# A change to a kernel

A Trainium2 kernel in raw Bass. Each change is traced through the code before it is run; then its result is given, and at the end why.

## The inputs

From the reference program:

~~~python
D_MODEL = 1024
BATCH = 1
SEQ = 512
DEPTH = 1
CHUNK = 64
ATT_HEADS = 8
ATT_KV_HEADS = 2
HEAD_DIM = 64
WINDOW = 128
WIN_CHUNKS = WINDOW // CHUNK
ATT_WIDTH = ATT_HEADS * HEAD_DIM
KV_WIDTH = ATT_KV_HEADS * HEAD_DIM
SSD_INNER = D_MODEL
SSD_HEAD_DIM = 64
SSD_HEADS = SSD_INNER // SSD_HEAD_DIM
SSD_GROUPS = 2
SSD_STATE = 64
CONV_WIDTH = 4
SSD_CONV_DIM = SSD_INNER + 2 * SSD_GROUPS * SSD_STATE
DT_MIN = 0.001
DT_MAX = 0.1
N_EXPERT_GROUPS = 4
EXPERTS_PER_GROUP = 8
N_EXPERTS = N_EXPERT_GROUPS * EXPERTS_PER_GROUP
TOP_K_INNER = 2
D_FF_EXPERT = 256
PLE_DIM = 256
LN_EPS = 1e-5
RMS_EPS = 1e-5
DN_ALPHA = (2 * DEPTH) ** 0.25
DN_BETA = (8 * DEPTH) ** -0.25
NEG_INF = -1e30
IN_PROJ_DIM = ATT_WIDTH + 2 * KV_WIDTH + SSD_INNER + SSD_CONV_DIM + SSD_HEADS + 2 * D_MODEL
kernel_name = 'hybrid_swa_ssd_hmoe_deepnorm'
~~~

The reference program's inputs, by name, type and shape:

~~~text
x: float32 [1, 512, 1024]
p: float32 [1, 1, 512, 256]
ln0_w: float32 [1024]
ln0_b: float32 [1024]
w_in: float32 [1, 1024, 5136]
b_gate: float32 [1, 2, 1024]
conv_w: float32 [1, 4, 1280]
conv_b: float32 [1, 1280]
dt_bias: float32 [1, 16]
a_log: float32 [1, 16]
d_skip: float32 [1, 16]
ssd_norm_w: float32 [1, 1024]
sinks: float32 [1, 8]
w_out_attn: float32 [1, 512, 1024]
w_out_ssd: float32 [1, 1024, 1024]
w_out: float32 [1, 1024, 1024]
ln1_w: float32 [1, 1024]
ln1_b: float32 [1, 1024]
w_router_group: float32 [1, 1024, 4]
b_router_group: float32 [1, 4]
w_router_expert: float32 [1, 1024, 32]
b_router_expert: float32 [1, 32]
w_exp_gate: float32 [1, 4, 8, 1024, 256]
w_exp_up: float32 [1, 4, 8, 1024, 256]
w_exp_down: float32 [1, 4, 8, 256, 1024]
w_ple: float32 [1, 256, 1024]
w_ple_gate: float32 [1, 1024, 1024]
b_ple_gate: float32 [1, 1024]
ln2_w: float32 [1, 1024]
ln2_b: float32 [1, 1024]
~~~

## The kernel

This version passes the check below. Parts that the changes do not touch are left out, as marked.

~~~python
from contextlib import ExitStack
import concourse.bass as bass
from concourse import mybir
ALU = mybir.AluOpType
ACT = mybir.ActivationFunctionType
F32 = mybir.dt.float32
F32R = mybir.dt.float32r
I32 = mybir.dt.int32
U32 = mybir.dt.uint32
AX = mybir.AxisListType
P = 128
D = 1024
S = 512
NT = S // P
KD = D // P
# ... lines 16 to 21 left out
NG, NPG, NE, FF = 4, 8, 32, 256
# ... lines 23 to 27 left out
SLOTS, SLOT = 12, 2048
CAP = 64
EXTRA = 2 * S // CAP - 1
PAIRS = NE // 2
MORE_PAIRS = (EXTRA + 1) // 2
LAST = PAIRS - 1
ROWS = (PAIRS + MORE_PAIRS) * 2 * CAP
ZERO_DMAS = ROWS // P // 2 + 1
PS = 256
# ... lines 37 to 65 left out
SLOT_OF = [seq % 4 for seq in range(PROJ)] + [0, 1, 2, 3, 4, 5, 0, 1, 8, 9]
# ... lines 67 to 71 left out
USED = uses()
FREED = USED[:PROJ - 4] + [USED[q] for q in (16, 17, 18, 19, 18, 19)] + [("pe_ya", KD)] * 2 + [("ys_read", 2), ("ys_read", 4)]
MOE_FREED = ([("pe_mix", 2 * NT)] * 2 + [("pe_ys", KD)] * 6 + [("pe_mix", 2 * NT)] * 2 + [("ys_read", KD)] * 2)
# ... lines 75 to 83 stand in the diff
    units = []
    def unit(key, banks, *free):
        units.append((key, banks, [(sems[n], v) for n, v in free]))
# ... lines 87 to 154 left out
    for kk in range(2):
        unit(("pT", kk), 1, ("pT_read", kk + 1))
    for i in range(NT):
        unit(("h1T", i), 2, ("h1T_read", i + 1))
# ... lines 159 to 170 stand in the diff
            at = key[1]
            continue
        if banks == 2:
# ... lines 174 to 176 left out
        for b in range(at, at + banks):
            for s, v in holder[b]:
                need[s.name] = (s, max(v, need.get(s.name, (s, 0))[1]))
# ... lines 180 to 190 stand in the diff
            return ctx.enter_context(nc.semaphore(name))
        with nc.sbuf_tensor("ring_r", [P, RING], F32R) as ring_r:
            with nc.sbuf_tensor("t_r", [P, 4096], F32R) as t_r:
                pass
            with nc.sbuf_tensor("arena_r", [P, ARENA], F32R) as arena_r:
                pass
        ring_words = ctx.enter_context(nc.sbuf_tensor("ring", [P, RING], F32))
        arena = ctx.enter_context(nc.sbuf_tensor("arena", [P, ARENA], F32))
        place = [0]
# ... lines 200 to 203 left out
        def at(base, n, parts=(0, P)):
            if base < RING:
                return ring_words[parts[0]:parts[0] + parts[1], base:base + n]
            return arena[parts[0]:parts[0] + parts[1], base - RING:base - RING + n]
        def shaped(base, pattern, rounded=False, **k):
            n = 1
            for v in k.values():
                n *= v
            if rounded:
                words = ring_r[:, base:base + n] if base < RING else arena_r[:, base - RING:base - RING + n]
            else:
                words = at(base, n)
            return words.rearrange(pattern, **k)
        R_RING = region(SLOTS * SLOT)
        R_T = region(4096)
        R_DT = region(2 * KD * 16)
        R_H, R_Z = region(4096), region(4096)
        R_X = region(5120)
        R_Y = region(2048)
        R_A = region(7168)
        ring = shaped(R_RING, "p (s k n) -> p s k n", s=SLOTS, k=KD, n=256)
        ringN = shaped(R_RING, "p (s k n) -> p s k n", s=SLOTS, k=2, n=D)
# ... lines 226 to 264 left out
        pT = shaped(R_X + 4096, "p (k t) -> p k t", k=2, t=S)
        pgw = [shaped(r, "p (k n) -> p k n", k=KD, n=PS) for r in (R_A + 3072, R_Y, R_Z, R_Z + SLOT)]
        wple = shaped(R_X + 2048, "p (k n) -> p k n", k=2, n=D)
        pgt = shaped(R_A + 6144, "p (b t) -> p b t", b=4, t=PS)
        h1_words = shaped(R_Z, "p (i n) -> p i n", i=NT, n=D)
        base = shaped(R_H, "p (i n) -> p i n", i=NT, n=D)
        h1 = shaped(R_Z, "p (i k n) -> p i k n", i=NT, k=KD, n=P)
        h1T = shaped(R_T, "p (i k t) -> p i k t", i=NT, k=KD, t=P)
        h1_again = shaped(R_Z, "p (i k n) -> p i k n", i=NT, k=KD, n=P)
        w_ln2, b_ln2 = at(R_T, D), at(R_T + D, D)
# ... lines 275 to 284 stand in the diff
        ident, upper, ones, upstrict = (at(region(P), P) for _ in range(4))
        par_rows = at(R_A, P, (0, 74))
        par = at(region(74), 74)
# ... lines 288 to 306 left out
        rv = [at(region(NT), NT) for _ in range(12)]
        iota_e = at(region(NE), NE)
        cnt = [at(R_A + 5888 + NE * j, NE) for j in range(6)]
        ctlf = at(region(EXTRA + 2), EXTRA + 2)
        second_half = shaped(R_A + 5120, "p (i r) -> p i r", i=NT, r=P)
        iota_c = at(R_DT, P)
        rowf = shaped(region(2 * NT), "p (i c) -> p i c", i=NT, c=2)
        mva = shaped(region(2 * NT), "p (i n) -> p i n", i=NT, n=2)
        sums = shaped(region(4 * NT), "p (i n) -> p i n", i=NT, n=4)
        row_id = at(region(PAIRS), PAIRS)
        row_of = at(region(2), 2)
        store_f = at(region(PAIRS), PAIRS)
        info = ctx.enter_context(nc.sbuf_tensor("info", [P, ROWS // P, 2], I32))
# ... lines 320 to 329 stand in the diff
        info_dram = nc.dram_tensor("row_info", [ROWS, 2], I32).ap()
        h1_dram = nc.dram_tensor("h1_rows", [S, D], F32).ap()
        slot_in = [sem(f"slot_in{s}") for s in range(SLOTS)]
# ... lines 333 to 344 left out
        s_consts = sem("consts")
# ... lines 346 to 355 left out
        s_eact_sb = sem("eact_sb")
        s_exp_done = sem("exp_done")
        s_fin_ready = sem("fin_ready")
        s_g_read = sem("g_read")
# ... lines 360 to 365 stand in the diff
        s_h_ready = sem("h_ready")
# ... lines 367 to 376 left out
        s_w_row = sem("w_row")
# ... lines 378 to 384 left out
        s_onehot_ready = sem("onehot_ready")
# ... lines 386 to 402 left out
        s_pe_pl = sem("pe_pl")
        s_pe_pt = sem("pe_pt")
        s_pe_q = sem("pe_q")
        s_pe_rk = sem("pe_rk")
# ... lines 407 to 421 left out
        s_pp_read = sem("pp_read")
# ... lines 423 to 429 stand in the diff
        s_rt_exp = sem("rt_exp")
        s_rt_read = sem("rt_read")
        s_sc_read = sem("sc_read")
        s_seg_read = sem("seg_read")
# ... lines 434 to 436 left out
        s_st_read = sem("st_read")
# ... lines 438 to 444 left out
        s_xT_mm = sem("xT_mm")
        s_xdec_ready = sem("xdec_ready")
        s_xdt_ready = sem("xdt_ready")
        s_xgT_sb = sem("xgT_sb")
        s_xt_read = sem("xt_read")
        s_yT_read = sem("yT_read")
# ... lines 451 to 454 left out
        s_y_mm = sem("y_mm")
        s_y_ready = sem("y_ready")
        s_ya_read = sem("ya_read")
# ... lines 458 to 461 left out
        s_zeroed = sem("zeroed")
# ... lines 463 to 477 stand in the diff
            return flat[:, 0:n]
        loads = stream_order(aps)
        wg = aps["w_exp_gate"].rearrange("l g e d f -> (l g e) d f")
        wu = aps["w_exp_up"].rearrange("l g e d f -> (l g e) d f")
        wd = aps["w_exp_down"].rearrange("l g e f d -> (l g e) f d")
# ... lines 483 to 487 left out
        def arrived(eng, seq):
            eng.wait_ge(slot_in[SLOT_OF[seq]], 16 * landings(SLOT_OF[seq], seq))
# ... lines 490 to 494 left out
        def expert_slot(parity, half, w):
            return 6 * parity + 3 * half + w
# ... lines 497 to 501 left out
        def _(sp):
# ... lines 503 to 506 left out
            for seq, parts in enumerate(loads):
                slot = SLOT_OF[seq]
                if seq >= 4:
                    name, value = FREED[seq - 4]
                    sp.wait_ge(sems[name], value)
                for src, rows, kind, columns in parts:
                    view = (ring if kind == "kn" else ringN)[rows, slot, :, columns]
                    sp.dma_start(view, src).then_inc(slot_in[slot], 16)
                if seq == 3:
# ... lines 516 to 519 left out
                    sp.dma_start(w_rt[:, :, NG:36], aps["w_router_expert"][0].rearrange("(p k) n -> p k n", p=P))\
                        .then_inc(s_wsmall_in, 16)
# ... lines 522 to 569 stand in the diff
                with sp.If(pairs > j):
                    sp.wait_ge(s_y_mm, j + LAST)
                    sp.wait_ge(s_pe_pl, 4 * NT)
                    sp.dma_start(h1_again, h1_dram.rearrange("(i p) (k n) -> p i k n", p=P, k=KD)).then_inc(s_h1_st, 16)
                    for half in range(2):
                        e = sp.value_load(ctl[0:1, bass.ds(j * 2 + half, 1)], min_val=0, max_val=NE - 1)
                        for w, t in ((0, wg), (1, wu)):
                            src = t[bass.ds(e, 1)].rearrange("a (p k) f -> p (a k) f", p=P)
                            slot = expert_slot(0, half, w)
                            sp.dma_start(ring[:, slot], src).then_inc(slot_in[slot], 16)
                        src = wd[bass.ds(e, 1)].rearrange("a (p k) n -> p (a k) n", p=P)
                        slot = expert_slot(0, half, 2)
                        sp.dma_start(ringN[:, slot], src).then_inc(slot_in[slot], 16)
                sp.nop()
        @block.gpsimd
        def _(pool):
            steps = [0]
            def link(ins):
                steps[0] += 1
                ins.then_inc(s_pool_step, 1)
                pool.wait_ge(s_pool_step, steps[0])
# ... lines 591 to 625 left out
            for dst, name in ((dt_bias, "dt_bias"), (a_row, "a_log"), (dskip, "d_skip"), (sink, "sinks"),
                              (rbias[:, 0:NG], "b_router_group"), (rbias[:, NG:36], "b_router_expert")):
                pool.dma_start(dst, aps[name].broadcast_to([P, dst.shape[1]])).then_inc(s_small_in, 16)
# ... lines 629 to 639 left out
            g.iota(iota_c, pattern=[[1, P]], base=0, channel_multiplier=0,
                   allow_small_or_imprecise_dtypes=True).then_inc(s_consts, 1)
            g.iota(row_id, pattern=[[2 * CAP, PAIRS]], base=0, channel_multiplier=1,
# ... lines 643 to 648 stand in the diff
            pool.dma_start(p_in, p_v).then_inc(s_p_in, 16)
# ... lines 650 to 656 stand in the diff
                        out=info_dram, out_offset=bass.IndirectOffsetOnAxis(ap=rowsU[:, 2 * i + c:2 * i + c + 1], axis=0),
                        in_=token_info[:, i, c, :], in_offset=None, bounds_check=ROWS - 1, oob_is_err=False)\
                        .then_inc(s_w_row, 16)
# ... lines 660 to 682 stand in the diff
                pool.wait_ge(s_y_act, p + 1)
                pool.wait_ge(s_y_dve, p + 1)
# ... lines 685 to 690 stand in the diff
            for c in range(2):
                for i in range(NT):
                    if c:
                        pool.wait_ge(y_gath[i], 16)
                    g.indirect_dma_start(
                        out=base[:, i, :], out_offset=None, in_=y_dram,
                        in_offset=bass.IndirectOffsetOnAxis(ap=rowsU[:, 2 * i + c:2 * i + c + 1], axis=0),
                        bounds_check=ROWS - 1, oob_is_err=True, compute_op=ALU.add).then_inc(y_gath[i], 16)
# ... lines 699 to 701 left out
        def _(pe):
            mm, tr = nc.tensor.matmul, nc.tensor.transpose
            def opened(key, n=512, banks=1):
# ... lines 705 to 710 stand in the diff
                o = opened(key, D, 2)
                for b in range(2):
                    t = mm(o[:, 512 * b:512 * b + 512], ones[0:1, :], ln_rows[:, D * j + 512 * b:D * j + 512 * b + 512],
# ... lines 714 to 716 left out
            tr(opened("par")[:, 0:74], par_rows, ident[0:74, 0:74]).then_inc(s_pe_par, 1)
# ... lines 718 to 945 left out
            for i in range(NT):
                pe.wait_ge(s_h1_ready, i + 1)
# ... lines 948 to 956 left out
            pe.wait_ge(s_wsmall_in, 16 * 4)
# ... lines 958 to 991 stand in the diff
                    flat = lambda t, a, b: t[:, a:b, :].rearrange("p i n -> p (i n)")
                    mm(o[:, 0:128], upstrict, flat(rw[0], 0, NT), start=True, stop=False)
# ... lines 994 to 999 stand in the diff
                    t = mm(o, h1_again[:, i, k, :], more_hot[:, i, :], start=(i == 0), stop=(i == NT - 1))
                return t
            def gate_up(former, parity, copied):
# ... lines 1003 to 1011 left out
                t.then_inc(s_gu_mm, 1)
# ... lines 1013 to 1026 left out
            def act_t(p, parity, before, signal):
                pe.wait_ge(s_eact_sb, p + 1)
# ... lines 1029 to 1038 left out
            def combine(rowsT, parity, i, signal):
                b0 = 4 + 2 * ((i + 1) % 2)
# ... lines 1041 to 1073 stand in the diff
                        for k in range(4):
                            t = gathered(psum[:, 2 + 5 * b, k * P:(k + 1) * P], 4 * b + k)
                        t.then_inc(s_xT_mm, 1)
# ... lines 1077 to 1081 left out
                    pe.wait_ge(s_y_act, j + LAST + 1)
                    pe.wait_ge(s_y_dve, j + LAST + 1)
# ... lines 1084 to 1104 left out
        def _(act):
# ... lines 1106 to 1258 left out
            def ple_tanh(n):
                act.wait_ge(s_pg_read, n + 1)
                A(pgt[:, n % 4, :], pgt[:, n % 4, :], ACT.Tanh, scale=0.5).then_inc(s_pg_tanh, 1)
            def rows_copy(p, buf, first):
                for b in range(2):
                    act.wait_ge(s_xT_mm, p * 2 + 1 + b)
                    src = bank(("xf", b)) if first else psum[:, 2 + 5 * b, :]
                    copy(xgT[buf][:, 4 * b:4 * b + 4, :], src.rearrange("p (k t) -> p k t", k=4)).then_inc(s_xgT_sb, 1)
            def hidden_tanh(p, u):
                act.wait_ge(s_gu_mm, p + 1)
                A(eth[:, u % 2, :], psum[:, u % 2, 0:FF], ACT.Tanh, scale=0.5).then_inc(s_tanh_sb, 1)
            def act_copy(turned, u, signal):
                act.wait_ge(*turned)
                copy(eactT[:, u % 2], psum[:, 3, 0:256].rearrange("p (k t) -> p k t", k=2)).then_inc(signal, 1)
# ... lines 1273 to 1275 left out
            def out_copy(made, stores, u, signal):
                act.wait_ge(*made)
# ... lines 1278 to 1300 stand in the diff
                    rows_copy(j + PAIRS, 0, False)
                    hidden_tanh(j + PAIRS, 0)
                    act_copy((s_aT_mm, j + LAST + 1), 0, s_aT_sb)
# ... lines 1304 to 1320 left out
        def _(dve):
            v = nc.vector
            steps, counts = [0], {}
            def link(ins):
                steps[0] += 1
                ins.then_inc(s_dve_step, 1)
                dve.wait_ge(s_dve_step, steps[0])
            def seen(s):
                counts[s.name] = counts.get(s.name, 0) + 1
                return counts[s.name]
# ... lines 1331 to 1664 left out
            dve.wait_ge(s_sel_ready, seen(s_sel_ready))
            dve.wait_ge(s_rt_exp, 2)
            link(v.tensor_reduce(rv[2], gl, AX.X, ALU.add))
            link(v.scalar_tensor_tensor(rv[7], rv[4], 1.0, rv[2], ALU.add, ALU.mult))
# ... lines 1669 to 1674 stand in the diff
                s = n // NT
                dve.wait_ge(s_pe_pl, n + 1)
                v.tensor_tensor(pgt[:, n % 4, :], ple_bank(n)[:, 0:PS], bple[:, PS * s:PS * (s + 1)], ALU.add)\
                    .then_inc(s_pg_read, 1)
                dve.wait_ge(s_pg_read, seen(s_pg_read))
            def ple_out(n):
                s, i = divmod(n, NT)
                dve.wait_ge(s_pg_tanh, n + 1)
                v.scalar_tensor_tensor(pgt[:, n % 4, :], pgt[:, n % 4, :], 1.0, ple_bank(n)[:, PS:2 * PS], ALU.add,
                                       ALU.mult).then_inc(s_pp_read, 1)
                dve.wait_ge(s_pp_read, seen(s_pp_read))
                dve.wait_ge(s_ah1_ready, i + 1)
                hs = slice(PS * s, PS * (s + 1))
                v.scalar_tensor_tensor(base[:, i, hs], pgt[:, n % 4, :], 0.5, base[:, i, hs], ALU.mult, ALU.add)\
# ... lines 1689 to 1713 stand in the diff
                link(v.tensor_copy(csum[1 - a][:, 0:d], csum[a][:, 0:d]))
# ... lines 1715 to 1736 stand in the diff
            pair_of = em[:, 0, 0:MORE_PAIRS]
            link(v.tensor_scalar(pair_of, iota_e[:, 0:MORE_PAIRS], 2.0, csum[:, NE - 1:NE], ALU.mult, ALU.subtract))
            link(v.tensor_scalar(pair_of, pair_of, 0.0, 0.0, ALU.is_lt, ALU.add, accum_out=ctlf[:, EXTRA + 1:EXTRA + 2]))
# ... lines 1740 to 1755 stand in the diff
                by_k = lambda t: t.rearrange("p (n k) -> p n k", k=2)
                e = eact_wide[:, u % 2]
# ... lines 1758 to 1764 stand in the diff
                local = ctlf[:, 0:2 * NT].rearrange("p (i c) -> p i c", c=2)
                v.tensor_scalar(local, rowf, float(offset), None, ALU.add).then_inc(s_weighted, 1)
                dve.wait_ge(s_weighted, former + 1)
                for c, to in enumerate((rows, second_half)):
                    for i in range(NT):
                        ins = v.scalar_tensor_tensor(to[:, i, :], iota_c[:, 0:P], local[:, i, c:c + 1],
                                                     rv[8 + c][:, i:i + 1].broadcast_to([P, P]), ALU.is_equal, ALU.mult)
                ins.then_inc(s_weighted, 1)
# ... lines 1773 to 1779 left out
            def out_half(made, stores, u, signal):
                dve.wait_ge(*made)
# ... lines 1782 to 1797 stand in the diff
                    dve.wait_ge(s_last_rows, 1)
# ... lines 1799 to 1804 stand in the diff
                    dve.wait_ge(s_more_added, j * 4 + 1)
# ... lines 1806 to 1808 left out
                    for c, to in enumerate((more_hot, second_half)):
                        v.tensor_tensor(to, iota_c.unsqueeze(1).broadcast_to([P, NT, P]),
                                        rowf[:, :, c:c + 1].broadcast_to([P, NT, P]), ALU.is_equal).then_inc(s_weighted, 1)
                    dve.wait_ge(s_weighted, j * 5 + 7)
                    v.tensor_tensor(more_hot, more_hot, second_half, ALU.add).then_inc(s_onehot_ready, 1)
                    v.tensor_scalar(rowf, rowf, -float(2 * CAP), None, ALU.add).then_inc(s_weighted, 1)
# ... lines 1815 to 1835 left out
def kernel(**inputs):
# ... lines 1837 to 1842 left out
    for name in _INS:
        a = _np.ascontiguousarray(inputs[name])
        arrays[f"in_{name}_dram"] = a
        aps[name] = nc.dram_tensor(f"in_{name}_dram", a.shape, _mybir.dt.from_np(a.dtype), kind="ExternalInput").ap()
# ... lines 1847 to 1850 left out
~~~

## The check

Each version is built for the chip and then run in the instruction-level simulator with its race detector on. The run must end, and the outputs must be finite and agree with the reference within bounds. A version can fail by a data race, a semaphore race, a deadlock, NaN or inf, wrong values, a read of memory that it has not written, or a refusal by the build. The simulator fills memory that was never written with NaN and refuses most reads of bytes that still belong to an earlier tile. The race detector takes semaphore waits and drains, with what follows from them, as order. Queue order serves between TensorE's matmuls and transposes, except in the row-tile case below; on another engine it does not order a compute instruction's write after an earlier compute instruction's read, whatever the distance. It also counts as data races, when nothing orders them, two engines on one PSUM bank and 32-partition quadrant, reads included; two matmuls from different row tiles of one tiling mode into one bank and quadrant; and two Pool instructions in which different Q7 cores both read or both write the same 16 partitions, the cores being counted from each operand's start partition. A wait on an engine's compute instruction covers its earlier compute instructions. Most reads of SBUF or PSUM bytes last written under another tensor's name are refused, padding included.

## Change 1, to the kernel above

~~~diff
--- before.py
+++ after.py
@@ -75,9 +75,15 @@
 RING = SLOTS * SLOT
 ARENA = 28512
 RANKS_AFTER = 1
-EARLY = 10
-LATE_FROM = 2
+FIRST_AFTER = 2
+EARLY = 5
 NO_TOKEN = 4 * ROWS
+FAR = 4 * ROWS
+LATE = {0: (((5, 1),), ((6, 0),), ((6, 1),)), 1: (((7, 0),), (), ((7, 1),))}
+LATE.update({p: (((6 + p, 0),), ((6 + p, 1),), ()) for p in range(2, 6)})
+LATE.update({p: (((12 + (p - 6) // 2, p % 2),), (), ()) for p in range(6, 14)})
+def ple_done(p, *places):
+    return [n for place in places for n, half in LATE.get(p, ((), (), ()))[place] if half]
 def gate_of(g):
     return g // 4 * 2 + g % 2, g % 4 // 2
 def psum_plan(sems):
@@ -159,12 +165,13 @@
         if i == 1:
             unit("rt", 1, ("rt_read", 1))
     for n in range(EARLY):
-        if n == EARLY - 1:
-            for b in range(2):
-                unit(("xf", b), 1, ("xgT_sb", b + 1))
         unit(("pl", n), 1, ("pp_read", n + 1))
         if n == RANKS_AFTER:
-            unit("rk", 1, ("rk_read", 1))
+            unit("rk", 1, ("rows_ready", 1))
+        if n == FIRST_AFTER:
+            unit("first", 1, ("first_read", 1))
+    for b in range(2):
+        unit(("xf", b), 1, ("xgT_sb", b + 1))
     place, holder, at = {}, [[] for _ in range(8)], 0
     for key, banks, free in units:
         if key[0] == "to":
@@ -180,11 +187,7 @@
             holder[b] = free
         place[key] = (at, list(need.values()))
         at += banks
-    last = {}
-    for b in range(8):
-        for s, v in holder[b]:
-            last[s.name] = (s, max(v, last.get(s.name, (s, 0))[1]))
-    return place, list(last.values())
+    return place, holder
 def block_kernel(nc, aps, out):
     with ExitStack() as ctx:
         def sem(name):
@@ -275,10 +278,11 @@
         eact_wide = shaped(R_X + 1024, "p (b k n) -> p b n k", b=2, k=2, n=P)
         eact = shaped(R_X + 1024, "p (b n) -> p b n", b=2, n=FF)
         eth = shaped(R_X + 1024 + 2 * FF, "p (b n) -> p b n", b=2, n=FF)
-        xg = [shaped(R_A + 3072 + D * b, "p (k n) -> p k n", k=KD, n=P) for b in range(2)]
-        xgT = [shaped(r, "p (k t) -> p k t", k=KD, t=P) for r in (R_X, R_A)]
-        eactT = shaped(R_A + 1024, "p (b k t) -> p b k t", b=2, k=2, t=P)
-        eout = shaped(R_Y, "p (b n) -> p b n", b=2, n=D)
+        xg = shaped(R_A, "p (k n) -> p k n", k=KD, n=P)
+        xgT = [shaped(r, "p (k t) -> p k t", k=KD, t=P) for r in (R_X, R_A + D)]
+        first_hot = [shaped(R_A + D + 512 * c, "p (i r) -> p i r", i=NT, r=P) for c in range(2)]
+        eactT = shaped(R_A + 5632, "p (b k t) -> p b k t", b=2, k=2, t=P)
+        eout = shaped(R_A + 3072, "p (b n) -> p b n", b=2, n=D)
         last_rows, last_rowsT = (shaped(R_X + 4096 + 512 * j, "p (i r) -> p i r", i=NT, r=P) for j in range(2))
         more_rows, more_rowsT = (shaped(R_T + 2048 + 512 * j, "p (i r) -> p i r", i=NT, r=P) for j in range(2))
         more_hot = shaped(R_T + 3072, "p (i r) -> p i r", i=NT, r=P)
@@ -320,10 +324,15 @@
         token_info = ctx.enter_context(nc.sbuf_tensor("token_info", [P, NT, 2, 2], I32))
         w_row = info[:, :, 0].bitcast(F32)
         row_info = info[:, :, :].rearrange("p q a -> p (q a)").bitcast(U32)
-        for c in range(2):
-            rv[8 + c] = token_info[:, :, c, 0].bitcast(F32)
         storeU = ctx.enter_context(nc.sbuf_tensor("storeU", [P, PAIRS], U32))
         rowsU = ctx.enter_context(nc.sbuf_tensor("rowsU", [P, 2 * NT], U32))
+        first_row = at(R_DT + P, NE)
+        above = at(R_DT + P + NE, S // CAP - 1)
+        first_w = at(R_DT + P + NE + 7, 1)
+        tokw = shaped(R_DT + P + NE + 8, "p (i c a) -> p i c a", i=NT, c=2, a=2)
+        for c in range(2):
+            rv[8 + c] = tokw[:, :, c, 0]
+        first_token = ctx.enter_context(nc.sbuf_tensor("first_token", [P, 1], U32))
         ctl = ctx.enter_context(nc.sbuf_tensor("ctl", [P, EXTRA + 2], I32))
         psum = ctx.enter_context(nc.psum_tensor("psum", [P, 8, 512], F32))
         y_dram = nc.dram_tensor("y_rows", [ROWS, D], F32).ap()
@@ -360,6 +369,7 @@
         s_gu_mm = sem("gu_mm")
         s_h1T_read = sem("h1T_read")
         s_h1_ready = sem("h1_ready")
+        s_first_read = sem("first_read")
         s_h1_st = sem("h1_st")
         s_store_ready = sem("store_ready")
         s_hT_read = sem("hT_read")
@@ -423,7 +433,6 @@
         s_prob_ready = sem("prob_ready")
         s_pt_read = sem("pt_read")
         s_q_read = sem("q_read")
-        s_rk_read = sem("rk_read")
         s_roots = sem("roots")
         s_last_normed = sem("last_normed")
         s_rows_ready = sem("rows_ready")
@@ -463,15 +472,15 @@
         sems = {x.name: x for x in (
             s_av_read, s_dtT_read, s_cb_act, s_cb_dve, s_conv_read, s_dt_read, s_g_read, s_h1T_read, s_h_ready, s_hT_read, s_xgT_sb,
             s_kv_read, s_mix_read, s_pT_read, s_par_read, s_pg_read, s_pp_read, s_pt_read, s_q_read,
-            s_rk_read, s_rt_read, s_sc_read, s_seg_read, s_st_read, s_xt_read, s_yT_read, s_ya_read,
+            s_rows_ready, s_first_read, s_rt_read, s_sc_read, s_seg_read, s_st_read, s_xt_read, s_yT_read, s_ya_read,
             s_yd_read, s_yo_read, s_ys_read, s_z_read, s_pe_g, s_pe_kv, s_pe_mix,
             s_pe_q, s_pe_xbc, s_pe_ya, s_pe_ys, s_pe_z)}
         x_in = [sem(f"x_in{i}") for i in range(NT)]
         y_gath = [sem(f"y_gath{i}") for i in range(NT)]
         pgw_in = [sem(f"pgw_in{b}") for b in range(2)]
         y_st = [sem(f"y_st{b}") for b in range(2)]
-        xg_in = [sem(f"xg_in{b}") for b in range(2)]
-        plan, plan_last = psum_plan(sems)
+        s_xg_in = sem("xg_in")
+        plan, holders = psum_plan(sems)
         def bank(key, n=512, banks=1):
             b = plan[key][0]
             flat = psum[:, b:b + banks, :].rearrange("p b n -> p (b n)")
@@ -522,48 +531,43 @@
             w_pg = aps["w_ple_gate"][0].rearrange("(p k) n -> p k n", p=P)
             def gate_slice(s):
                 sp.dma_start(pgw[s], w_pg[:, :, PS * s:PS * (s + 1)]).then_inc(pgw_in[s % 2], 16)
-            def gate_up_weights(p):
+            def weights_in(p, places):
                 for half in range(2):
-                    for w, t in ((0, wg), (1, wu)):
+                    for w, t in ((0, wg), (1, wu), (2, wd)):
+                        if 3 * half + w not in places:
+                            continue
                         slot = expert_slot(p % 2, half, w)
                         if p < 2:
                             name, value = MOE_FREED[slot]
                             sp.wait_ge(sems[name], value)
-                        elif half == w == 0:
-                            sp.wait_ge(s_gu_mm, p - 1)
                         src = t[p * 2 + half].rearrange("(p k) f -> p k f", p=P)
-                        sp.dma_start(ring[:, slot], src).then_inc(slot_in[slot], 16)
-            def down_weights(p):
-                for half in range(2):
-                    slot = expert_slot(p % 2, half, 2)
-                    if p < 2:
-                        name, value = MOE_FREED[slot]
-                        sp.wait_ge(sems[name], value)
-                    elif half == 0:
-                        sp.wait_ge(s_y_mm, p - 1)
-                    src = wd[p * 2 + half].rearrange("(p k) n -> p k n", p=P)
-                    sp.dma_start(ringN[:, slot], src).then_inc(slot_in[slot], 16)
+                        sp.dma_start((ringN if w == 2 else ring)[:, slot], src).then_inc(slot_in[slot], 16)
             sp.wait_ge(s_pe_ya, KD)
             gate_slice(1)
+            weights_in(0, (2, 3, 4, 5))
+            weights_in(1, (0, 1))
             sp.wait_ge(s_ys_read, KD)
             gate_slice(0)
+            weights_in(1, (4, 5))
+            for i in range(NT - 1):
+                sp.wait_ge(s_h1_ready, i + 1)
+                sp.dma_start(h1_dram[i * P:(i + 1) * P], h1_words[:, i, :]).then_inc(s_h1_st, 16)
             sp.wait_ge(s_pe_mix, 2 * NT)
             sp.dma_start(wple, aps["w_ple"][0].rearrange("(k p) n -> p k n", p=P)).then_inc(s_wsmall_in, 16)
-            gate_up_weights(0)
-            down_weights(0)
-            for i in range(NT):
-                sp.wait_ge(s_h1_ready, i + 1)
-                sp.dma_start(h1_dram[i * P:(i + 1) * P], h1_words[:, i, :]).then_inc(s_h1_st, 16)
-            gate_up_weights(1)
+            weights_in(0, (0, 1))
+            sp.wait_ge(s_h1_ready, NT)
+            sp.dma_start(h1_dram[3 * P:4 * P], h1_words[:, 3, :]).then_inc(s_h1_st, 16)
+            weights_in(1, (2, 3))
             sp.wait_ge(s_h1_st, 16 * NT)
             sp.wait_ge(s_ah1_ready, NT)
             sp.wait_ge(s_pe_h1T, NT)
             gate_slice(2)
             gate_slice(3)
-            down_weights(1)
             for p in range(2, PAIRS):
-                gate_up_weights(p)
-                down_weights(p)
+                sp.wait_ge(s_gu_mm, p - 1)
+                weights_in(p, (0, 1, 3, 4))
+                sp.wait_ge(s_y_mm, p - 1)
+                weights_in(p, (2, 5))
             sp.wait_ge(s_ctl_ready, 1)
             pairs = sp.value_load(ctl[0:1, EXTRA + 1:EXTRA + 2], min_val=0, max_val=MORE_PAIRS)
             with sp.Fori(0, MORE_PAIRS) as j:
@@ -643,6 +647,12 @@
                    allow_small_or_imprecise_dtypes=True).then_inc(s_consts, 1)
             for c in range(2):
                 g.iota(token_info[:, :, c, 1], pattern=[[P, NT]], base=0, channel_multiplier=1).then_inc(s_consts, 1)
+                g.iota(tokw[:, :, c, 1], pattern=[[P, NT]], base=0, channel_multiplier=1,
+                       allow_small_or_imprecise_dtypes=True).then_inc(s_consts, 1)
+            g.iota(first_row, pattern=[[CAP, NE]], base=0, channel_multiplier=0,
+                   allow_small_or_imprecise_dtypes=True).then_inc(s_consts, 1)
+            g.iota(above, pattern=[[CAP, S // CAP - 1]], base=CAP, channel_multiplier=0,
+                   allow_small_or_imprecise_dtypes=True).then_inc(s_consts, 1)
             g.iota(row_of, pattern=[[-CAP, 2]], base=0, channel_multiplier=1,
                    allow_small_or_imprecise_dtypes=True).then_inc(s_consts, 1)
             pool.wait_ge(s_pe_yT, NT)
@@ -650,7 +660,17 @@
             pool.wait_ge(s_pe_ys, KD)
             for dst, name, landed in ((A1w, "ln1_w", s_ln_in), (A1b, "ln1_b", s_ln_in), (bple, "b_ple_gate", s_bple_in)):
                 pool.dma_start(dst, aps[name].broadcast_to([P, D])).then_inc(landed, 16)
-            pool.wait_ge(s_rows_ready, 2)
+            def rows_fetched(p):
+                pool.wait_ge(s_xT_mm, 2 * p)
+                tokens = row_info[:, 2 * p + 1:2 * p + 2] if p else first_token[:, :]
+                g.indirect_dma_start(
+                    out=xg.rearrange("p k n -> p (k n)"), out_offset=None, in_=h1_dram,
+                    in_offset=bass.IndirectOffsetOnAxis(ap=tokens, axis=0),
+                    bounds_check=S - 1, oob_is_err=False).then_inc(s_xg_in, 16)
+            pool.wait_ge(s_h1_st, 16 * NT)
+            pool.wait_ge(s_first_read, 1)
+            rows_fetched(0)
+            pool.wait_ge(s_rows_ready, 1)
             for i in range(NT):
                 for c in range(2):
                     g.indirect_dma_start(
@@ -660,23 +680,11 @@
             pool.wait_ge(s_w_row, 16 * 2 * NT)
             pool.dma_start(info[:, :, :], info_dram.rearrange("(q p) a -> p q a", p=P),
                            allow_slow_non_contiguous=True).then_inc(s_w_row, 16)
-            def rows_fetched(p):
-                if p >= 2:
-                    pool.wait_ge(s_xT_mm, 2 * (p - 1))
-                g.indirect_dma_start(
-                    out=xg[p % 2].rearrange("p k n -> p (k n)"), out_offset=None, in_=h1_dram,
-                    in_offset=bass.IndirectOffsetOnAxis(ap=row_info[:, 2 * p + 1:2 * p + 2], axis=0),
-                    bounds_check=S - 1, oob_is_err=False).then_inc(xg_in[p % 2], 16)
-            pool.wait_ge(s_pe_pl, NT)
-            pool.wait_ge(s_h1_st, 16 * NT)
             pool.wait_ge(s_w_row, 16 * 2 * NT + 16)
-            rows_fetched(0)
             rows_fetched(1)
             pool.wait_ge(s_store_ready, 1)
             for p in range(LAST):
-                if p + 2 <= LAST:
-                    rows_fetched(p + 2)
-                else:
+                if p == LAST - 1:
                     pool.wait_ge(s_pe_pl, 4 * NT)
                     for dst, name in ((w_ln2, "ln2_w"), (b_ln2, "ln2_b")):
                         pool.dma_start(dst, aps[name].broadcast_to([P, D])).then_inc(s_ln_in, 16)
@@ -685,6 +693,8 @@
                 g.indirect_dma_start(
                     out=y_dram, out_offset=bass.IndirectOffsetOnAxis(ap=storeU[:, p:p + 1], axis=0), in_=eout[:, p % 2, :],
                     in_offset=None, bounds_check=ROWS - 1, oob_is_err=False).then_inc(y_st[p % 2], 16)
+                if p + 2 <= LAST:
+                    rows_fetched(p + 2)
             for parity in range(2):
                 pool.wait_ge(y_st[parity], 16 * (PAIRS // 2 - parity))
             pool.wait_ge(s_base_ready, 4 * NT)
@@ -705,6 +715,10 @@
                 for s, v in plan[key][1]:
                     pe.wait_ge(s, v)
                 return bank(key, n, banks)
+            def freed(*banks):
+                for b in banks:
+                    for s, v in holders[b]:
+                        pe.wait_ge(s, v)
             pe.wait_ge(s_consts, 4)
             pe.wait_ge(s_ln0_in, 32)
             for j, key in enumerate(("ln0_w", "ln0_b")):
@@ -958,34 +972,38 @@
             pe.wait_ge(s_pT_read, 2)
             def ple_bank(n):
                 return bank(("pl", n)) if n < EARLY else psum[:, 6, :]
-            def ple_gate(n, ks):
+            def ple_half(n, half):
                 s, i = divmod(n, NT)
-                pe.wait_ge(pgw_in[s % 2], 16 * (s // 2 + 1))
-                for k in ks:
+                if half == 0:
+                    pe.wait_ge(pgw_in[s % 2], 16 * (s // 2 + 1))
+                    if n == EARLY:
+                        freed(6)
+                    elif n > EARLY:
+                        pe.wait_ge(s_pp_read, n)
+                for k in range(4 * half, 4 * half + 4):
                     mm(ple_bank(n)[:, 0:PS], h1T[:, i, k, :], pgw[s][:, k, :], start=(k == 0), stop=(k == KD - 1))
-            def ple_in(n):
-                s, i = divmod(n, NT)
-                for k in range(2):
-                    t = mm(ple_bank(n)[:, PS:2 * PS], pT[:, k, i * P:(i + 1) * P], wple[:, k, PS * s:PS * (s + 1)],
-                           start=(k == 0), stop=(k == 1))
-                t.then_inc(s_pe_pl, 1)
-            def rows_turned_in(p, first):
-                pe.wait_ge(xg_in[p % 2], 16 * (p // 2 + 1))
+                if half:
+                    for k in range(2):
+                        t = mm(ple_bank(n)[:, PS:2 * PS], pT[:, k, i * P:(i + 1) * P], wple[:, k, PS * s:PS * (s + 1)],
+                               start=(k == 0), stop=(k == 1))
+                    t.then_inc(s_pe_pl, 1)
+            def rows_turned_in(p):
+                pe.wait_ge(s_xg_in, 16 * p + 16)
                 for b in range(2):
-                    if first:
+                    if p == 0:
                         o = opened(("xf", b))
                     else:
                         pe.wait_ge(s_xgT_sb, 2 * p - 1 + b)
+                        if p == 1:
+                            freed(2 + 5 * b)
                         o = psum[:, 2 + 5 * b, :]
                     for k in range(4):
-                        t = tr(o[:, k * P:(k + 1) * P], xg[p % 2][:, 4 * b + k, :], ident)
+                        t = tr(o[:, k * P:(k + 1) * P], xg[:, 4 * b + k, :], ident)
                     t.then_inc(s_xT_mm, 1)
             for n in range(EARLY):
-                if n == EARLY - 1:
-                    rows_turned_in(0, True)
                 opened(("pl", n))
-                ple_gate(n, range(KD))
-                ple_in(n)
+                ple_half(n, 0)
+                ple_half(n, 1)
                 if n == RANKS_AFTER:
                     pe.wait_ge(s_sel_ready, 1)
                     o = opened("rk", 160)
@@ -994,6 +1012,15 @@
                     mm(o[:, 32:128], ones, flat(upto, 0, NT - 1), start=False, stop=True)
                     t = mm(o[:, 128:160], ones, flat(upto, NT - 1, NT), start=True, stop=True)
                     t.then_inc(s_pe_rk, 1)
+                if n == FIRST_AFTER:
+                    pe.wait_ge(s_onehot_ready, 2)
+                    o = opened("first", 2)
+                    for i in range(NT):
+                        for c in range(2):
+                            t = mm(o, first_hot[c][:, i, :], tokw[:, i, c, :], start=(i == c == 0), stop=(i == NT - 1 and c == 1))
+                    t.then_inc(s_pe_rk, 1)
+            rows_turned_in(0)
+            ple_half(EARLY, 0)
             sides = [slice(half * CAP, (half + 1) * CAP) for half in range(2)]
             def gathered(o, k):
                 for i in range(NT):
@@ -1041,33 +1068,37 @@
                 for b in range(2):
                     t = mm(psum[:, b0 + b, :], rowsT[:, i, :], eout[:, parity, 512 * b:512 * b + 512], start=True, stop=True)
                 t.then_inc(signal, 1)
-            for s, v in plan_last:
-                pe.wait_ge(s, v)
             for p in range(PAIRS):
                 q = p // 2
+                after_gate, after_act, after_down = LATE.get(p, ((), (), ()))
+                if p < 2:
+                    freed(p)
                 gate_up(q, p % 2, 2 * p + 2)
+                for n, half in after_gate:
+                    ple_half(n, half)
+                if 0 < p < LAST:
+                    rows_turned_in(p + 1)
                 if p == LAST:
                     break
-                rows_turned_in(p + 1, False)
-                late = EARLY + (p - LATE_FROM) // 2
-                late = late if p >= LATE_FROM and late < 4 * NT else None
-                if late is not None:
-                    if p % 2 == 0:
-                        pe.wait_ge(s_pp_read, late)
-                    ple_gate(late, range(4 * (p % 2), 4 * (p % 2) + 4))
+                if p == 0:
+                    freed(3, 4, 5)
                 act_t(p, p % 2, p, s_aT_mm)
-                if late is not None and p % 2:
-                    ple_in(late)
+                for n, half in after_act:
+                    ple_half(n, half)
                 if p == LAST - 1:
                     pe.wait_ge(s_last_rows, 1)
                     rows_turned(last_rows, s_last_rows)
                 down(p, q, p % 2, (s_aT_sb, p + 1), s_y_mm)
+                for n, half in after_down:
+                    ple_half(n, half)
+                if p == 0:
+                    rows_turned_in(1)
             pe.wait_ge(s_last_rows, 3)
             pe.wait_ge(s_ctl_ready, 1)
             pairs = pe.value_load(ctl[0:1, EXTRA + 1:EXTRA + 2], min_val=0, max_val=MORE_PAIRS)
             with pe.Fori(0, MORE_PAIRS) as j:
                 with pe.If(pairs > j):
-                    pe.wait_ge(s_onehot_ready, j + 1)
+                    pe.wait_ge(s_onehot_ready, j + 3)
                     pe.wait_ge(s_h1_st, j * 16 + 16 * NT + 16)
                     for b in range(2):
                         pe.wait_ge(s_xgT_sb, j * 2 + 2 * PAIRS - 1 + b)
@@ -1278,23 +1309,29 @@
                 if not (isinstance(stores, int) and stores == 0):
                     act.wait_ge(y_st[u % 2], stores)
                 copy(eout[:, u % 2, 0:512], psum[:, 4, :]).then_inc(signal, 1)
-            for n in range(EARLY):
-                if n == EARLY - 1:
-                    rows_copy(0, 0, True)
+            for n in range(EARLY - 1):
                 ple_tanh(n)
+            rows_copy(0, 0, True)
+            ple_tanh(EARLY - 1)
             for p in range(PAIRS):
                 q = p // 2
                 hidden_tanh(p, p % 2)
+                if 0 < p < LAST:
+                    rows_copy(p + 1, (p + 1) % 2, False)
                 if p == LAST:
                     break
-                rows_copy(p + 1, (p + 1) % 2, False)
+                for n in ple_done(p, 0):
+                    ple_tanh(n)
                 act_copy((s_aT_mm, p + 1), p % 2, s_aT_sb)
-                late = EARLY + (p - LATE_FROM) // 2
-                if p >= LATE_FROM and p % 2 and late < 4 * NT:
-                    ple_tanh(late)
+                for n in ple_done(p, 1):
+                    ple_tanh(n)
                 if p == LAST - 1:
                     rows_turned(last_rowsT, (s_last_rows, 2), s_last_rows)
                 out_copy((s_y_mm, p + 1), 16 * q, p % 2, s_y_act)
+                for n in ple_done(p, 2):
+                    ple_tanh(n)
+                if p == 0:
+                    rows_copy(1, 1, False)
             pairs = act.value_load(ctl[0:1, EXTRA + 1:EXTRA + 2], min_val=0, max_val=MORE_PAIRS)
             with act.Fori(0, MORE_PAIRS) as j:
                 with act.If(pairs > j):
@@ -1669,6 +1706,7 @@
             link(v.reciprocal(rv[7], rv[7]))
             link(v.tensor_scalar(rv[8], rv[7], 0.5, None, ALU.mult))
             link(v.tensor_tensor(rv[9], rv[8], rv[4], ALU.mult))
+            link(v.tensor_copy(token_info[:, :, :, 0].bitcast(F32), tokw[:, :, :, 0]))
             def ple_bank(n):
                 return bank(("pl", n)) if n < EARLY else psum[:, 6, :]
             def ple_sum(n):
@@ -1689,25 +1727,37 @@
                     .then_inc(s_base_ready, 1)
                 dve.wait_ge(s_base_ready, seen(s_base_ready))
             dve.wait_ge(s_bple_in, 16)
-            for n in range(RANKS_AFTER + 1):
-                ple_sum(n)
+            ple_sum(0)
             dve.wait_ge(s_pe_rk, 1)
-            rk = bank("rk", 160)
-            rank, count = t4, cnt[0]
-            link(v.tensor_copy(rank, rk[:, 0:128].rearrange("p (i n) -> p i n", i=NT)))
-            v.tensor_copy(count, rk[:, 128:160])\
-                .then_inc(s_rk_read, 1)
-            dve.wait_ge(s_rk_read, seen(s_rk_read))
-            dve.wait_ge(s_consts, 9)
+            dve.wait_ge(s_consts, 13)
+            ranks, count = bank("rk", 128).rearrange("p (i n) -> p i n", i=NT), bank("rk", 160)[:, 128:160]
+            per_e = lambda r: r.unsqueeze(1).broadcast_to([P, NT, NE])
+            oh12, both = (shaped(R_A + 5120 + NT * NE * j, "p (c i n) -> p c i n", c=2, i=NT, n=NE) for j in (1, 3))
+            def rows_by_choice(out):
+                link(v.tensor_tensor(t5, t5, ranks, ALU.add))
+                link(v.tensor_tensor(t5, t5, per_e(first_row), ALU.add))
+                link(v.tensor_tensor(both, oh12, t5.unsqueeze(1).broadcast_to([P, 2, NT, NE]), ALU.mult))
+                link(v.tensor_reduce(out.rearrange("p i c -> p c i"), both, AX.X, ALU.add))
+            link(v.tensor_scalar(t5, ranks, float(CAP), float(FAR), ALU.is_ge, ALU.mult))
+            rows_by_choice(rowf)
+            for c in range(2):
+                v.tensor_tensor(first_hot[c], iota_c.unsqueeze(1).broadcast_to([P, NT, P]),
+                                rowf[:, :, c:c + 1].broadcast_to([P, NT, P]), ALU.is_equal).then_inc(s_onehot_ready, 1)
+            ple_sum(1)
+            ple_out(0)
+            more, csum = cnt[1], [cnt[2], cnt[3]]
+            steps_over = both.rearrange("p c i n -> p (c i n)")[:, 0:NE * (S // CAP - 1)].rearrange("p (e b) -> p e b", e=NE)
+            link(v.tensor_tensor(steps_over, count.unsqueeze(2).broadcast_to([P, NE, S // CAP - 1]),
+                                 above.unsqueeze(1).broadcast_to([P, NE, S // CAP - 1]), ALU.is_gt))
+            link(v.tensor_reduce(more, steps_over, AX.X, ALU.add))
             for half in range(2):
                 q = slice(half * CAP, (half + 1) * CAP)
-                ins = v.tensor_tensor(store_f[q], count[q, half:NE:2], row_of[q, half:half + 1].broadcast_to([CAP, PAIRS]),
-                                      ALU.is_gt)
-                link(ins)
-            more, csum = cnt[1], [cnt[2], cnt[3]]
-            link(v.tensor_scalar(more, count, float(CAP), None, ALU.is_gt))
-            for b in range(2, S // CAP):
-                link(v.scalar_tensor_tensor(more, count, float(CAP * b), more, ALU.is_gt, ALU.add))
+                link(v.tensor_tensor(store_f[q], count[q, half:NE:2], row_of[q, half:half + 1].broadcast_to([CAP, PAIRS]),
+                                     ALU.is_gt))
+            dve.wait_ge(s_pe_rk, 2)
+            link(v.tensor_copy(first_w, bank("first", 1)))
+            v.tensor_copy(first_token[:, :], bank("first", 2)[:, 1:2]).then_inc(s_first_read, 1)
+            dve.wait_ge(s_first_read, seen(s_first_read))
             link(v.tensor_copy(csum[0], more))
             a = 0
             for d in (1, 2, 4, 8, 16):
@@ -1715,22 +1765,17 @@
                 link(v.tensor_tensor(csum[1 - a][:, d:NE], csum[a][:, d:NE], csum[a][:, 0:NE - d], ALU.add))
                 a = 1 - a
             csum = csum[a]
-            first_row, jump = cnt[4], cnt[5]
-            link(v.tensor_scalar(first_row, iota_e, float(CAP), None, ALU.mult))
+            jump = cnt[5]
             link(v.tensor_tensor(jump, csum, more, ALU.subtract))
             link(v.tensor_scalar(jump, jump, float(NE - 1), float(CAP), ALU.add, ALU.mult))
             link(v.tensor_tensor(jump, jump, first_row, ALU.subtract))
-            per_e = lambda r: r.unsqueeze(1).broadcast_to([P, NT, NE])
-            link(v.tensor_scalar(t5, rank, float(CAP), None, ALU.is_ge))
-            link(v.tensor_tensor(t5, t5, per_e(jump), ALU.mult))
-            link(v.tensor_tensor(rank, rank, t5, ALU.add))
-            link(v.tensor_tensor(rank, rank, per_e(first_row), ALU.add))
-            rows2 = rowsU[:, :].rearrange("p (i c) -> p i c", c=2)
-            for c, oh in ((0, oh1), (1, oh2)):
-                link(v.tensor_tensor(t5, rank, oh, ALU.mult))
-                link(v.tensor_reduce(rowf[:, :, c], t5, AX.X, ALU.add))
-                v.tensor_copy(rows2[:, :, c], rowf[:, :, c]).then_inc(s_rows_ready, 1)
-                dve.wait_ge(s_rows_ready, seen(s_rows_ready))
+            link(v.scalar_tensor_tensor(t5, ranks, float(CAP), per_e(jump), ALU.is_ge, ALU.mult))
+            rows_by_choice(rowf)
+            v.tensor_copy(rowsU[:, :], rowf.rearrange("p i c -> p (i c)")).then_inc(s_rows_ready, 1)
+            dve.wait_ge(s_rows_ready, seen(s_rows_ready))
+            link(v.tensor_scalar(store_f, store_f, -float(4 * ROWS), float(4 * ROWS), ALU.mult, ALU.add))
+            link(v.tensor_tensor(store_f, store_f, row_id, ALU.add))
+            v.tensor_copy(storeU[:, :], store_f).then_inc(s_store_ready, 1)
             for j in range(EXTRA + 1):
                 link(v.tensor_scalar(em[:, 0, :], csum, float(j), 0.0, ALU.is_le, ALU.add, accum_out=ctlf[:, j:j + 1]))
             link(v.tensor_scalar(ctlf[:, 0:EXTRA + 1], ctlf[:, 0:EXTRA + 1], float(NE - 1), None, ALU.min))
@@ -1740,16 +1785,10 @@
             v.tensor_copy(ctl[:, :], ctlf)\
                 .then_inc(s_ctl_ready, 1)
             dve.wait_ge(s_ctl_ready, seen(s_ctl_ready))
-            link(v.tensor_scalar(store_f, store_f, -float(4 * ROWS), float(4 * ROWS), ALU.mult, ALU.add))
-            link(v.tensor_tensor(store_f, store_f, row_id, ALU.add))
-            v.tensor_copy(storeU[:, :], store_f).then_inc(s_store_ready, 1)
-            for n in range(EARLY):
-                if RANKS_AFTER < n:
-                    ple_sum(n)
-                if n >= RANKS_AFTER:
-                    ple_out(n - RANKS_AFTER)
-            for n in range(EARLY - RANKS_AFTER, EARLY):
-                ple_out(n)
+            for n in range(2, EARLY):
+                ple_sum(n)
+                ple_out(n - 1)
+            ple_out(EARLY - 1)
             def hidden(p, u):
                 dve.wait_ge(s_tanh_sb, p + 1)
                 hg, hu = psum[:, u % 2, 0:FF], psum[:, u % 2, FF:2 * FF]
@@ -1758,7 +1797,7 @@
                 v.scalar_tensor_tensor(e, by_k(eth[:, u % 2, :]), 1.0, by_k(hg), ALU.add, ALU.mult).then_inc(s_eact_a, 1)
                 dve.wait_ge(s_eact_a, p + 1)
                 if isinstance(p, int) and p < LAST:
-                    v.scalar_tensor_tensor(e, e, w_row[:, p:p + 1], by_k(hu), ALU.mult, ALU.mult).then_inc(s_eact_sb, 1)
+                    v.scalar_tensor_tensor(e, e, w_row[:, p:p + 1] if p else first_w, by_k(hu), ALU.mult, ALU.mult).then_inc(s_eact_sb, 1)
                 else:
                     v.tensor_tensor(e, e, by_k(hu), ALU.mult).then_inc(s_eact_sb, 1)
             def rows_weighted(rows, offset, former, signal):
@@ -1782,16 +1821,16 @@
                 if not (isinstance(stores, int) and stores == 0):
                     dve.wait_ge(y_st[u % 2], stores)
                 v.tensor_copy(eout[:, u % 2, 512:1024], psum[:, 5, :]).then_inc(signal, 1)
-            dve.wait_ge(s_w_row, 16 * 2 * NT + 16)
             for p in range(PAIRS):
                 q = p // 2
+                if p == 1:
+                    dve.wait_ge(s_w_row, 16 * 2 * NT + 16)
                 hidden(p, p % 2)
                 if p == LAST:
                     break
-                late = EARLY + (p - LATE_FROM) // 2
-                if p >= LATE_FROM and p % 2 and late < 4 * NT:
-                    ple_sum(late)
-                    ple_out(late)
+                for n in ple_done(p, 0, 1):
+                    ple_sum(n)
+                    ple_out(n)
                 if p == LAST - 1:
                     dve.wait_ge(s_pe_pl, 4 * NT)
                     rows_weighted(last_rows, -2 * CAP * LAST, 0, s_last_rows)
@@ -1799,6 +1838,9 @@
                     v.tensor_scalar(rowf, rowf, -float(2 * CAP * PAIRS), None, ALU.add).then_inc(s_weighted, 1)
                     v.tensor_copy(rv[11], rv[8]).then_inc(s_more_added, 1)
                 out_half((s_y_mm, p + 1), 16 * q, p % 2, s_y_dve)
+                for n in ple_done(p, 2):
+                    ple_sum(n)
+                    ple_out(n)
             pairs = dve.value_load(ctl[0:1, EXTRA + 1:EXTRA + 2], min_val=0, max_val=MORE_PAIRS)
             with dve.Fori(0, MORE_PAIRS) as j:
                 with dve.If(pairs > j):
~~~

### Trace

Step 1. Hunks in order.
- Constants: `EARLY` 10 to 5, new `FIRST_AFTER`, `FAR`, table `LATE`, `ple_done`.
- PSUM plan: "xf" now follows the "pl" units, new unit "first", "rk" is freed by `rows_ready`; per-bank `holders` are returned.
- Layout: one `xg` at R_A, `xgT[1]` and `first_hot` at R_A+1024, `eout` at R_A+3072, `eactT` at R_A+5632; `first_row`, `above`, `first_w`, `tokw` in R_DT+128 onward; tensor `first_token`.
- Semaphores: `s_first_read` and `s_xg_in` added, `s_rk_read` and `xg_in` dropped.
- SP: `weights_in` replaces two helpers and the order of loads changes.
- Pool: four more iotas, fetch 0 uses `first_token`, later fetches follow the store.
- PE: `freed`, `ple_half`, a "first" matmul, new order in the pair loop.
- ACT: new order of tanh and row copies.
- DVE: ranks read in PSUM, `rows_by_choice`, new order, `first_w` for pair 0.

Step 2. Does LATE cover n = 5..15 once each? `ple_half(EARLY, 0)` runs before the loop. Pair 0 has (5,1), (6,0), (6,1); pair 1 has (7,0), (7,1); pairs 2..5 give 8..11; pairs 6..13 give 12..15, half p%2. Each n gets half 0 then half 1, so `s_pe_pl` reaches 16 at p = 13, before the waits for `4 * NT` at p = 14. In bank 6, half 0 of each n above `EARLY` waits `s_pp_read, n`, which `ple_out(n-1)` raises after its PSUM reads; n = `EARLY` waits `freed(6)`. The gate group stops before the second `start=True` clears the bank's bits, so nothing is lost.

Step 3. Can the three engines lock up in pair 0? PE: gate_up(0), (5,1), `freed(3, 4, 5)`, act_t, (6,0), down, (6,1), turn of 1. (6,0) needs pp_read 6, so DVE sum(5) and out(5) and ACT tanh(5). DVE takes `ple_done(0, 0, 1)` = [5] after hidden(0); ACT takes [5] before act_copy. Neither needs (6,0). Afterwards ACT does out_copy(0), tanh(6), `rows_copy(1, 1, False)`; DVE does out_half(0), sum(6), out(6). PE's (6,1) and turn of 1 come without needing them.

Step 4. Pair 1: (7,0) needs pp_read 7, given by out(6). The turn of 2 needs xg_in 48: Pool at p = 0 waits y_act 1 and y_dve 1, stores, then waits xT_mm 4, raised at the end of PE's pair 0. Pair 2: (8,0) needs pp_read 8 from out(7), which follows out_half(1). A late trip, p = 13: Pool fetches 15; at p = 14 PE turns 15 and ACT copies it. Counts meet: `s_xg_in` 16p+16, `s_xgT_sb` 2p-1+b.

Step 5. Is one `xg` safe? `pool.wait_ge(s_xT_mm, 2 * p)` means the turn of p-1 is complete, and that turn had waited for fetch p-1's full 16p. So two fetches are never in flight on one semaphore.

Step 6. Prologue. DVE: sum(0), pe_rk 1, `first_hot` (onehot 2), sum(1), out(0), pe_rk 2, `first_read`, `rows_ready`. PE: pl0, pl1, rk, pl2, first on onehot 2. No edge goes backward. `rows_turned_in(0)` needs fetch 0, which needs h1_st 64 and first_read; SP's stores wait only on h1_ready and mix events. ACT copies rows 0 before tanh(4), and PE has issued pl4 and the turn by then. `freed(6)`, whichever unit held bank 6, waits on one of these events.

Step 7. PSUM banks. With a the bank of pl0: pl1 a+1, rk a+2, pl2 a+3, first a+4, pl3 a+5, pl4 a+6, xf0 a+7, xf1 a again, behind pp_read 1. rk's last PSUM reads, `rows_by_choice(rowf)` and `count`, precede `s_rows_ready`. Banks 0 and 1 are guarded by `freed(p)`, 3..5 by `freed(3, 4, 5)`, 2 and 7 by `freed(2 + 5 * b)`, 6 by `freed(6)`. All eight are covered.

Step 8. R_A overlaps. `eout` 3072..5120 lies on `pgw[0]`, read by n = 0..3, before any y_mm. Slice 1 in R_Y is read until n = 7, and `eout` has left R_Y. `both` 5504..5760 and `cnt` 5888..6080 lie on `eactT`; ACT writes that only after `s_aT_mm`, behind eact_sb, behind all that DVE work. `second_half` ends at 5632, where `eactT` begins. `pgt` starts at 6144. `first_hot` is read by PE before xT_mm 3, which gates the copy into `xgT[1]`. What else sits at R_A..2048, and where `t5` and `em` sit, is in left-out lines. DVE's visible consumers all precede `s_first_read`, except `t5`, `em` and `cnt`.

Step 9. SP slots. Pair 0 places 2..5 are slots 2..5 (pe_ys), places 0, 1 slots 0, 1 (pe_mix); pair 1 places 0, 1 are slots 6, 7, places 4, 5 slots 10, 11 (ys_read), places 2, 3 slots 8, 9 (pe_mix). Each still waits `MOE_FREED[slot]`. For p ≥ 2, gu_mm p-1 and y_mm p-1 cover pair p-2's reads.

Step 10. Values. `first_hot[c]` matches row 0..127 against `rowf`; a rank of at least 64 adds 4*ROWS and never matches. The matmul over i and c gives weight and token per row; empty rows give 0 and 0, within bounds. The start flag `i == c == 0` is true once. `more` counts thresholds 64..448 below count, as the old sum did. `rowf` is then rebuilt with `jump`, after linked DVE waits that cover the `first_hot` reads.

Step 11. Operands and first writes. Each DVE instruction has one PSUM tensor input at most (`t5` with `ranks`, `row_of` with `count`), which is what the Trainium skill's PSUM page requires. `oh12` with a broadcast has three free dims, and the vector engine's tensor-tensor layout is given as 3-D patterns. `tokw` index words come from Pool, covered by `dve.wait_ge(s_consts, 13)` (9 plus 4) and then onehot 2 for PE; its weights are linked on DVE. R_DT use ends at 184 of 256 words. The wait that frees R_DT before `iota_c` is in left-out lines. `first_w` is linked before hidden(0); pair 1 onward waits `s_w_row` 144. `token_info` is copied before rows_ready.

Step 12. Extra phase: onehot starts at 2, so `j + 3` matches one increment per trip. No other printed wait changes count.

Step 13. No fault stands in the printed lines. The riskiest new access is fetch 0 into R_A, ahead of the scatter; `pool.wait_ge(s_first_read, 1)` with `s_h1_st` at 64 closes it as far as is printed. The remaining risk is a data race or overlap with a tile whose place is left out. The forecast is a pass.

Verdict before the run: it passes the check (chance of passing: 76 in 100).

### Result

The version passed the check. It also gave the right result on a Trainium2 chip.

## Why change 1 passed

A near version deadlocked:

~~~text
DeadlockException: Deadlock detected!
simulate(): machine quiescent with 36 timeline(s) still parked — deadlock:
  core 0 I-169: parked on SemWait { wait: SyncWait { sync_type: semaphore, id: 139, ant_name: Some("gu_mm"), wait_mode: sem_ge_imm, wait_value: Some(1), wait_reg: None }, receive_overhead_ns: 0 }
  core 0 I-3159: parked on SemWait { wait: SyncWait { sync_type: semaphore, id: 206, ant_name: Some("rk_read"), wait_mode: sem_ge_imm, wait_value: Some(1), wait_reg: None }, receive_overhead_ns: 29 }
[cut]
~~~

From that version to this one:

~~~diff
--- before.py
+++ after.py
@@ -80,5 +80,5 @@
 NO_TOKEN = 4 * ROWS
 FAR = 4 * ROWS
-LATE = {0: (((5, 1), (6, 0)), (), ((6, 1),)), 1: (((7, 0),), (), ((7, 1),))}
+LATE = {0: (((5, 1),), ((6, 0),), ((6, 1),)), 1: (((7, 0),), (), ((7, 1),))}
 LATE.update({p: (((6 + p, 0),), ((6 + p, 1),), ()) for p in range(2, 6)})
 LATE.update({p: (((12 + (p - 6) // 2, p % 2),), (), ()) for p in range(6, 14)})
@@ -168,5 +168,5 @@
         unit(("pl", n), 1, ("pp_read", n + 1))
         if n == RANKS_AFTER:
-            unit("rk", 1, ("rk_read", 1))
+            unit("rk", 1, ("rows_ready", 1))
         if n == FIRST_AFTER:
             unit("first", 1, ("first_read", 1))
@@ -434,5 +434,4 @@
         s_pt_read = sem("pt_read")
         s_q_read = sem("q_read")
-        s_rk_read = sem("rk_read")
         s_roots = sem("roots")
         s_last_normed = sem("last_normed")
@@ -474,5 +473,5 @@
             s_av_read, s_dtT_read, s_cb_act, s_cb_dve, s_conv_read, s_dt_read, s_g_read, s_h1T_read, s_h_ready, s_hT_read, s_xgT_sb,
             s_kv_read, s_mix_read, s_pT_read, s_par_read, s_pg_read, s_pp_read, s_pt_read, s_q_read,
-            s_rk_read, s_first_read, s_rt_read, s_sc_read, s_seg_read, s_st_read, s_xt_read, s_yT_read, s_ya_read,
+            s_rows_ready, s_first_read, s_rt_read, s_sc_read, s_seg_read, s_st_read, s_xt_read, s_yT_read, s_ya_read,
             s_yd_read, s_yo_read, s_ys_read, s_z_read, s_pe_g, s_pe_kv, s_pe_mix,
             s_pe_q, s_pe_xbc, s_pe_ya, s_pe_ys, s_pe_z)}
@@ -1322,6 +1321,8 @@
                 if p == LAST:
                     break
+                for n in ple_done(p, 0):
+                    ple_tanh(n)
                 act_copy((s_aT_mm, p + 1), p % 2, s_aT_sb)
-                for n in ple_done(p, 0, 1):
+                for n in ple_done(p, 1):
                     ple_tanh(n)
                 if p == LAST - 1:
~~~

The change reads the rank counts in place in PSUM, so the `rk` bank may be reused only after the last read. `unit("rk", 1, ("rows_ready", 1))` keeps that right: the reads of `ranks` and `count` all precede the `s_rows_ready` increment. PE meets the wait only in `freed(...)`, after the "first" matmuls on which DVE's later prologue depends, so no cycle forms.

The near version left `("rk_read", 1)` there. DVE is the same in both versions and no longer increments `s_rk_read`, so the count stays 0. I-3159, parked on `rk_read` for 1, is that wait, likely on PE. `gu_mm` for 1 is also unmet, so `gate_up(0)` never finished; the wait likely stands in `freed(6)` or `freed(0)`. A wait no instruction increments never ends: that rule comes from the code and the message.

A second cycle stood behind it (not run). There `(6, 0)` came before `act_t` and waits `pp_read` 6, hence `ple_out(5)` and tanh 5; ACT gave tanh 5 only after `act_copy`, which waits `s_aT_mm` 1 from the `act_t` behind `(6, 0)`. Here `(6, 0)` follows `act_t`, and `ple_done(p, 0)` precedes `act_copy`; either alone breaks it.

The trace in hindsight. The forecast was right. Steps 3 and 7 decided it: pair 0's order and the `rk` release.

Step 6, "wait only on h1_ready and mix events", is false: SP first waits `s_pe_ya`, `s_ys_read` and, through `MOE_FREED`, `pe_ys`.

Step 8, "visible consumers all precede `s_first_read`, except `t5`, `em` and `cnt`", is false: the second `rows_by_choice` uses `oh12` and `both` later, at R_A+5248 to 5760, clear of fetch 0 at R_A to R_A+1024.

Step 12, "No other printed wait changes count", is false: `s_consts` goes 9 to 13, Pool's `s_rows_ready` 2 to 1.

Step 1, "later fetches follow the store", is false for fetch 1: `rows_fetched(1)` stands before the loop, ahead of the first store; only fetches 2 to 15 follow one.

Step 8, which puts all else at R_A..2048 in left-out lines, is false in part: the printed `par_rows = at(R_A, P, (0, 74))` lies there. PE transposes it before the "first" matmuls, so fetch 0, behind `s_first_read`, comes after that read.

Steps 8 and 11 left R_A's remaining tenants and R_DT's release to left-out lines; the passes showed no fault there.

To carry over. When a change removes a copy out of PSUM, check that the bank's release names a semaphore still incremented after the last in-place read. When late matmuls move within a pair, follow each engine's order around the loop for a cycle.
